# A change to a kernel

A Trainium2 kernel in raw Bass. Each change is traced through the code before it is run; then its result is given, and at the end why.

## The inputs

From the reference program:

~~~python
D_MODEL = 2048
BATCH = 1
SEQ = 256
DEPTH = 2
HEAD_DIM = 128
D_MIX = D_MODEL
N_HEADS_A = 10
N_HEADS_B = 6
N_HEADS_C = 8
N_HEADS_D = 8
IDX_HEADS = 16
IDX_DIM = 64
TOPK_MAX = 256
DILATED = ((128, 1), (512, 4), (2048, 16))
BLOCK = 128
ROPE_THETA = 10000.0
EPS = 1e-6
A_Q = N_HEADS_A * HEAD_DIM
IDX_Q = IDX_HEADS * IDX_DIM
B_W = N_HEADS_B * HEAD_DIM
C_W = N_HEADS_C * HEAD_DIM
D_W = N_HEADS_D * HEAD_DIM
SPLIT0 = (A_Q, HEAD_DIM, HEAD_DIM, IDX_Q, IDX_DIM, IDX_HEADS, B_W, B_W, B_W, D_MIX)
SPLIT1 = (C_W, C_W, C_W, D_W, D_W, D_W, N_HEADS_D, D_MIX)
IN0 = sum(SPLIT0)
IN1 = sum(SPLIT1)
F32 = jnp.float32
DEPTH_2 = 1
MIX_WIDTH = D_MODEL
NSA_HEADS = 8
NSA_KV_HEADS = 2
HEAD_DIM_2 = MIX_WIDTH // 2 // NSA_HEADS
NSA_WIDTH = NSA_HEADS * HEAD_DIM_2
GQA_GROUP = NSA_HEADS // NSA_KV_HEADS
KV_WIDTH = NSA_KV_HEADS * HEAD_DIM_2
ROPE_DIM = HEAD_DIM_2 // 4
ROPE_THETA_2 = 500000.0
CMP_LEN = 32
CMP_STRIDE = 16
CMP_HIDDEN = 2 * HEAD_DIM_2
SEL_LEN = 64
N_GATES = 3
def setup_inputs(seed=0):
    out = dict(first_inputs(seed))
    for name, value in second_inputs(seed + 1).items():
        if name != "x":
            out[name + "_2"] = value
    return out
def setup_inputs(seed=0):
    import zlib
    import numpy as np
    out = dict(_drawn_inputs(seed))
    spreads = {}
    factors = {'norm0': 3.512,
     'norm1': 4.839,
     'ff1_pre_g_2': 4.094,
     'ff1_post_g_2': 5.879,
     'mix_pre_g_2': 3.349,
     'mix_post_g_2': 13.265,
     'cmp_pos_k_2': 6.599,
     'nsa_gate_b_2': 46.309,
     'rg_b_a_2': 54.633,
     'rg_b_i_2': 40.988,
     'attn_out_g_2': 26.37,
     'rec_out_g_2': 26.669,
     'ff2_pre_g_2': 22.841,
     'ff2_post_g_2': 36.728,
     'ple_pre_g_2': 34.367,
     'ple_post_g_2': 25.248,
     'cmp_pos_v_2': 5.906,
     'conv_b_2': 4.946}
    for name, (base, spread) in spreads.items():
        noise = np.random.default_rng([zlib.crc32(name.encode()), seed]).standard_normal(out[name].shape)
        drawn = base * np.exp(spread * noise) if base else spread * noise
        out[name] = __import__('jax').numpy.asarray(drawn.astype(out[name].dtype))
    for name, factor in factors.items():
        out[name] = (out[name] * factor).astype(out[name].dtype)
    return out
~~~

## The kernel

This version passes the check below. Parts that the changes do not touch are left out, as marked.

~~~python
from contextlib import ExitStack
import numpy as np
import concourse.bass as bass
from concourse import mybir
F32 = mybir.dt.float32
F32R = mybir.dt.float32r
I32 = mybir.dt.int32
ACT = mybir.ActivationFunctionType
ALU = mybir.AluOpType
AX_X = mybir.AxisListType.X
P = 128
SEQ = 256
NT = SEQ // P
D = 2048
KC = D // P
BW = 512
UC = 4
UNIT = UC * BW
RAW = 4
PARTS = 2
DFF = 5632
FB = DFF // BW
# ... lines 23 to 65 left out
def build(nc, t):
    blocks = []
    def plan(w, c0, widths, chunks=KC):
        first = len(blocks)
        for width in widths:
            u = blocks[-1][0] + len(blocks[-1][4]) if blocks else 0
            blocks.append((u, w, c0, width, [(k, min(UC, chunks - k)) for k in range(0, chunks, UC)]))
            c0 += width
        return first
    def plan_other(units):
        blocks.append((blocks[-1][0] + len(blocks[-1][4]), None, 0, 0, [None] * units))
        return len(blocks) - 1
    L0_QKV = plan(t["w_in0"], 0, [BW] * 9 + [G0 - 9 * BW])
    L0_GATE = plan(t["w_in0"], G0, [BW] * 4)
    L0_OUT = plan(t["w_out0"], 0, [BW] * 4)
    L1_QKV = plan(t["w_in1"], 0, [BW] * 12)
    L1_GATE = plan(t["w_in1"], FL, [BW] * 3 + [260, 260])
    L1_OUT = plan(t["w_out1"], 0, [BW] * 4)
    FF1 = plan_other(12 * FB)
    MIX_REC = plan(t["w_in_2"], ZG, [BW] * 3 + [268, 268])
    MIX_QKV = plan(t["w_in_2"], 0, [BW] * 5)
    CMP = plan_other(4)
    plan_other(4)
    MIX_OUT = plan(t["w_out_2"], 0, [BW] * 4)
    FF2 = plan_other(12 * FB)
    PLE_GATE = plan(t["w_ple_gate_2"], 0, [BW] * 4)
    PLE_PROJ = plan(t["w_ple_proj_2"], 0, [BW] * 4, 2)
    N_UNITS = blocks[-1][0] + 1
    first_unit = [b[0] for b in blocks]
    pair_of, drains_before, drains = {}, {}, [0, 0]
    for b in range(len(blocks)):
        if b not in (FF1, FF2):
            pair_of[b] = sum(drains) % 2
            drains_before[b] = drains[pair_of[b]]
            drains[pair_of[b]] += 1
    block_of = {}
    for b, blk in enumerate(blocks):
        for n in range(len(blk[4])):
            block_of[blk[0] + n] = (b, n)
    turned_before, gained_before, n_turned, n_gained = {}, {}, 0, 0
    for name, steps, normed in (("n0", 8, True), ("y0", 8, False), ("n1", 8, True), ("y1", 8, False),
                                ("ff1", 8, True), ("h1", 2 * FB, False), ("mix", 8, True), ("attn", 4, True),
                                ("ff2", 8, True), ("h2", 2 * FB, False), ("ple", 8, True), ("p", 2, False)):
        turned_before[name], gained_before[name] = n_turned, n_gained
        n_turned += steps
        n_gained += steps if normed else 0
    with ExitStack() as ctx:
        def sb(name, shape, dt=F32):
            return ctx.enter_context(nc.sbuf_tensor(name, shape, dt))
# ... lines 115 to 123 stand in the diff
        ones = sb("ones", [P, P])
        causal = sb("causal", [P, 3 * P])
        other_mask = sb("other_mask", [P, 3 * P])
        upto = sb("upto", [P, NT, SEQ])
        rope128 = sb("rope128", [P, 2, NT, 64])
        rope64 = sb("rope64", [P, 2, NT, 32])
# ... lines 130 to 136 stand in the diff
        scaled = sb("scaled", [P, 2, BW])
        gained = sb("gained", [P, 2, UC, P])
        h_hi = sb("h_hi", [P, UC, SEQ], F32R)
        h_lo = sb("h_lo", [P, UC, SEQ], F32R)
        ps = ctx.enter_context(nc.psum_tensor("ps", [P, 8, BW], F32))
        z0 = z[:, 0:2 * W0].rearrange("p (t n) -> p t n", t=NT)
        z1 = z[:, 0:2 * W1].rearrange("p (t n) -> p t n", t=NT)
        z2 = z[:, 0:2 * W2].rearrange("p (t n) -> p t n", t=NT)
        rot_a, rot_b = z[:, 13984:14752], z[:, 14752:15520]
        ik_twice = z[:, 15520:15776].rearrange("p (t n) -> p t n", t=NT)
        grow = z[:, 12288:14336]
        out2 = z[:, 2048:6144].rearrange("p (t n) -> p t n", t=NT)
        silu = z[:, 0:1024].rearrange("p (t n) -> p t n", t=NT)
        hid = z[:, 1024:2048].rearrange("p (t n) -> p t n", t=NT)
        ple_gate = z[:, 6144:10240].rearrange("p (t n) -> p t n", t=NT)
        p_in = z[:, 10240:10752].rearrange("p (t n) -> p t n", t=NT)
        qkT = work[:, 0:1024].rearrange("p (b n) -> p b n", b=2)
        neg = work[:, 1024:1792].rearrange("p (b n) -> p b n", b=2)
        prob = work[:, 1792:2560].rearrange("p (b n) -> p b n", b=2)
        probT = work[:, 2560:2944]
        rest_a = work[:, 2944:3456]
        rest_b = work[:, 3456:3840]
        GAIN = {"n0": 0, "n1": 16, "ff1": 32, "mix": 48, "attn": 64, "rec": 72, "ff2": 80, "ple": 96}
        CONV, CONVB, BA, BI, LAM, INV, POSK, POSV = 112, 144, 152, 160, 168, 176, 192, 224
        m4sp = st[:, 0:8]
        ssq, root, rstd, half_rstd, half_square = (st[:, o:o + 2] for o in (8, 10, 12, 14, 28))
        output_rstd, first_rstd, next_factor, next_mean = (st[:, o:o + 2] for o in (30, 178, 180, 182))
        post_ssq, next_ssq, small = (st[:, o:o + 8].rearrange("p (t j) -> p t j", t=NT) for o in (336, 344, 184))
        ff_weighted = z[:, 6144:10240].rearrange("p (t n) -> p t n", t=NT)
        last_weighted = [z[:, o:o + 2 * BW].rearrange("p (t n) -> p t n", t=NT) for o in (0, 1024, 10752, 14336)]
        low = st[:, 16:20].rearrange("p (b n) -> p b n", b=2)
        total = st[:, 20:24].rearrange("p (b n) -> p b n", b=2)
        inv = st[:, 24:26]
        share = st[:, 26:28]
        neg_log_f = st[:, 32:48].rearrange("p (t h) -> p t h", t=NT)
        forget_b, gate_bias = st[:, 48:56], st[:, 56:80]
        nsa_gates = st[:, 80:128].rearrange("p (t h) -> p t h", t=NT)
        best8 = st[:, 128:144].rearrange("p (t n) -> p t n", t=NT)
        idx_w = st[:, 144:176].rearrange("p (t n) -> p t n", t=NT)
# ... lines 176 to 198 left out
        raw_landed = [sem(f"raw_landed_{j}") for j in range(RAW)]
        hi_ready = sem("hi_ready")
        parts_ready = sem("parts_ready")
        parts_used = sem("parts_used")
# ... lines 203 to 235 left out
        for b in range(len(blocks)):
            if b < L0_GATE or L1_QKV <= b < L1_GATE or MIX_REC <= b < CMP:
                drain_kind[b] = "copy"
            elif MIX_OUT <= b < FF2:
                drain_kind[b] = "output"
            elif b < L0_OUT or L1_GATE <= b < L1_OUT:
                gate_no[b] = len(gate_no) + 1
                drain_kind[b] = "gate"
            elif b < L1_QKV or L1_OUT <= b < FF1:
                drain_kind[b] = "residual"
            elif CMP <= b < MIX_OUT:
                drain_kind[b] = "gelu"
            elif PLE_GATE <= b < PLE_PROJ:
                drain_kind[b] = "tanh"
            elif b >= PLE_PROJ:
                drain_kind[b] = "gated"
        def place_of(b):
            _, _, c0, width, _ = blocks[b]
            if b < L0_OUT:
                return z0[:, :, c0:c0 + width]
            if L1_QKV <= b < L1_OUT:
                return z1[:, :, c0:c0 + width]
            if MIX_REC <= b < CMP:
                return z2[:, :, c0:c0 + width]
            if MIX_OUT <= b < FF2 or b >= PLE_PROJ:
                return out2[:, :, c0:c0 + width]
            if b >= PLE_GATE:
                return ple_gate[:, :, c0:c0 + width]
            return res[:, :, c0:c0 + width]
        def added_before(no):
            return no * (4 * FB + 1) + 1
        def summed(b):
            return ps[:, 2 * pair_of[b]:2 * pair_of[b] + 2, 0:blocks[b][3]]
        def each(eng, count, body):
            pairs = count // 2
            if pairs >= 3:
                with eng.Fori(0, pairs) as i:
                    for r in range(2):
                        body(i * 2 + r, i, r)
            else:
                for n in range(2 * pairs):
# ... lines 277 to 284 stand in the diff
            for pair in range(2):
                eng.wait_ge(drained[pair], drained_before(b, pair))
        jobs = []
        for h in range(10):
            jobs.append((z0, QA + h * HD, KA, VA, "sparse"))
        for h in range(6):
            jobs.append((z0, QB + h * HD, KB + h * HD, VB + h * HD, "dilated"))
        for h in range(8):
            jobs.append((z1, QC + h * HD, KCC + h * HD, VC + h * HD, "stick"))
        for h in range(8):
            jobs.append((z1, QD + h * HD, KD + h * HD, VD + h * HD, "forget"))
        for h in range(8):
            jobs.append((z2, ZQ + h * HD, ZKS + h // 4 * HD, ZVS + h // 4 * HD, "selected"))
            jobs.append((z2, ZQ + h * HD, ZKW + h // 4 * HD, ZVW + h // 4 * HD, "window"))
        beside = [1, 0] * 8 + [3] + [4] * 3 + [3] * 4 + [2] * 7 + [1] + [0] * 16
        def lagging(advance):
            held = [0]
            def before(n):
                if beside[n]:
                    advance(held[0])
            def after(n):
                if beside[n]:
                    advance(beside[n] - 1)
                else:
                    advance(held[0])
                held[0] = 1 if beside[n] else 0
            def flush():
                advance(held[0])
            return before, after, flush
        keys_of = (slice(0, P), slice(P, 3 * P))
        @block.sync
# ... lines 316 to 322 stand in the diff
            def load_block(b):
                u, w, c0, width, units = blocks[b]
                for g, (k0, n) in enumerate(units):
                    if b == L0_QKV:
                        if g == 0:
                            sp.dma_start(ident[:], t["ident"]).then_inc(first_landed, 16)
                            sp.dma_start(cols[:], t["cols"]).then_inc(first_landed, 16)
                        c = slice(g * BW, (g + 1) * BW)
                        sp.dma_start(res[:, :, c], t["x"][:, :, c]).then_inc(x_landed[g], 16)
                    j = (u + g) % RAW
                    load(u + g, j, slot(j, n, width),
                         w[k0 * P:(k0 + n) * P, c0:c0 + width].rearrange("(k p) n -> p k n", p=P), u < RAW)
            def load_run(b, count):
                u, w, c0, width, units = blocks[b]
                def body(n, i, r):
                    for j, (k0, m) in enumerate(units):
                        load(n * 4 + (u + j), j, slot(j, m, width),
                             w[k0 * P:(k0 + m) * P, bass.ds(n * BW + c0, BW)].rearrange("(k p) n -> p k n", p=P))
                each(sp, count, body)
            def load_ff(b, gate, up, down, then):
                u0 = first_unit[b]
                def gate_up(u, i):
                    for m, w in enumerate((gate, up)):
                        for j in range(4):
                            load(u + (4 * m + j), j, slot(j, UC, BW),
                                 w[j * BW:(j + 1) * BW, bass.ds(i * BW, BW)].rearrange("(k p) n -> p k n", p=P))
                def down4(u, i):
                    for j in range(4):
                        load(u + j, j, slot(j, UC, BW),
                             down[bass.ds(i * BW, BW), j * BW:(j + 1) * BW].rearrange("(k p) n -> p k n", p=P))
                gate_up(u0, 0)
                then()
                with sp.Fori(0, FB - 1) as i:
                    gate_up(i * 12 + (u0 + 8), i + 1)
                    down4(i * 12 + (u0 + 16), i)
                down4(u0 + 12 * FB - 4, FB - 1)
            def load_gain(row):
                sp.dma_start(grow, t["rows"][row:row + 1, :].to_broadcast([P, D])).then_inc(grow_landed, 16)
            load_block(L0_QKV)
# ... lines 362 to 367 left out
            sp.wait_ge(group_gated, 4)
            sp.dma_start(other_mask[:], t["strict"]).then_inc(strict_landed, 16)
# ... lines 370 to 372 left out
            for b in range(4):
                load_block(L1_OUT + b)
                if b == 0:
                    sp.wait_ge(group_gated, 8)
                    load_gain(0)
            def ff1_gain():
                sp.wait_ge(res_gained, 4)
                load_gain(1)
            load_ff(FF1, t["ff1_w_gate"], t["ff1_w_up"], t["ff1_w_down"], ff1_gain)
            for b in range(5):
                load_block(MIX_REC + b)
            sp.wait_ge(st_done, turned_before["mix"] + 8)
            for m, name in enumerate(("rg_w_a", "rg_w_i")):
                sp.dma_start(rg[:, m], t[name].rearrange("b i j -> i b j")).then_inc(mix_landed, 16)
            for m, name in enumerate(("cmp_k_w2", "cmp_v_w2")):
                sp.dma_start(cmp_w2[:, m], t[name].rearrange("(k p) n -> p k n", p=P)).then_inc(mix_landed, 16)
            for b in range(5):
                load_block(MIX_QKV + b)
            for m, name in enumerate(("cmp_k_w1", "cmp_v_w1")):
                for j in range(4):
                    load(first_unit[CMP] + 4 * m + j, j, raw[:, j, :].rearrange("p (l n) -> p l n", l=8),
                         t[name][j * 1024:(j + 1) * 1024, :].rearrange("(l p) n -> p l n", p=P))
            for b in range(4):
                load_block(MIX_OUT + b)
                if b == 0:
                    sp.wait_ge(st_scaled, 4)
                    load_gain(2)
            def ff2_gain():
                all_drained(sp, FF2)
                load_gain(3)
                sp.dma_start(p_in, t["p"]).then_inc(p_landed, 16)
            load_ff(FF2, t["ff2_w_gate"], t["ff2_w_up"], t["ff2_w_down"], ff2_gain)
            for b in range(4):
                load_block(PLE_GATE + b)
            sp.wait_ge(grow_used, 2)
            load_gain(4)
            for b in range(4):
                load_block(PLE_PROJ + b)
            for g in range(4):
                sp.wait_ge(res_updated, 24 + 2 * g + 2)
                c = slice(g * BW, (g + 1) * BW)
                sp.dma_start(t["out"][:, :, c], res[:, :, c]).then_inc(out_landed, 16)
            sp.wait_ge(out_landed, 64)
        CONSTANTS = (("causal", causal), ("dilated", other_mask), ("upto", upto),
                     ("rope128", rope128), ("rope64", rope64), ("cmp_ok", cmp_ok),
                     ("positions", position))
        @block.gpsimd
        def _(pool):
            for name, tile in CONSTANTS:
                shape = tile[:]
                if name in ("upto",):
                    shape = shape.rearrange("p t n -> p (t n)")
                if name.startswith("rope"):
                    shape = shape.rearrange("p c t n -> p (c t n)")
                pool.dma_start(shape, t[name]).then_inc(const_landed, 16)
            pool.dma_start(forget_b, t["b_f1"].to_broadcast([P, 8])).then_inc(const_landed, 16)
            pool.dma_start(gate_bias, t["nsa_gate_b"].to_broadcast([P, 24])).then_inc(const_landed, 16)
            nc.gpsimd.memset(ones[:], 1.0).then_inc(made["const_made"], 1)
            pool.wait_ge(group_gated, 8)
            nc.gpsimd.memset(out2, 0.0).then_inc(added, 1)
            pool.wait_ge(made["rec_out_squared"], 1)
            nc.gpsimd.memset(work[:, 0:2048], 0.0).then_inc(made["cmp_cleared"], 1)
            pool.wait_ge(res_updated, 16)
            nc.gpsimd.memset(out2, 0.0).then_inc(added, 1)
        ALL_CONST = 16 * (len(CONSTANTS) + 2)
        @block.tensor
        def _(pe):
# ... lines 440 to 447 stand in the diff
                        s = slice(tt * P, (tt + 1) * P)
                        nc.tensor.matmul(o, x[0][:, k0 + c, s], hi[:, c, 0:width], start=first and c == 0, stop=False)
                        nc.tensor.matmul(o, x[0][:, k0 + c, s], lo[:, c, 0:width], start=False, stop=False)
                        m = nc.tensor.matmul(o, x[1][:, k0 + c, s], hi[:, c, 0:width], start=False,
                                             stop=last and c == n - 1)
                m.then_inc(parts_used, 1)
            def advance(n, x=(x_hi, x_lo)):
                for _ in range(n):
                    u = at[0]
                    b, place = block_of[u]
                    _, _, _, width, units = blocks[b]
                    if place == 0 and drains_before[b]:
                        pe.wait_ge(drained[pair_of[b]], drains_before[b])
                    unit(u, u % RAW, *units[place], width, 2 * pair_of[b], place == 0, place == len(units) - 1, x)
                    at[0] += 1
            def run(b, count):
                u, _, _, width, units = blocks[b]
                def body(n, i, r):
                    pair = pair_of[b + r]
                    pe.wait_ge(drained[pair], i + drains_before[b + r])
                    for j, (k0, m) in enumerate(units):
                        unit(n * 4 + (u + j), j, k0, m, width, 2 * pair, j == 0, j == len(units) - 1)
                each(pe, count, body)
                at[0] = u + 4 * count
            def turn(name, s, chunks, r=None):
                r = s % 2 if r is None else r
                k = s + turned_before[name]
                if not isinstance(k, int) or k >= 2:
                    pe.wait_ge(st_done, k - 1)
                for c, chunk in enumerate(chunks):
                    m = nc.tensor.transpose(ps[:, 6 + r, c * P:(c + 1) * P], chunk, ident[:])
                m.then_inc(st_turned, 1)
            def turn_group(name, g, src, ready):
                for tt in range(NT):
                    ready(2 * g + tt)
                    turn(name, 2 * g + tt, [src(tt, g * UC + c) for c in range(UC)])
            def staged(name, g, groups=4):
                pe.wait_ge(st_done, turned_before[name] + 2 * min(g + 1, groups))
            def first_block(name, src, ready, next_unit, groups=4):
# ... lines 487 to 623 left out
            def first_gate_unit(b):
                def unit_of(g):
                    if g == 0:
                        pe.wait_ge(drained[1], drained_before(b, 1))
                    u = first_unit[b] + g
                    unit(u, u % RAW, g * UC, UC, BW, 2, g == 0, g == 3)
                return unit_of
            def feed_forward(b, no, hname):
                u0 = first_unit[b]
                h0 = no * FB
                a0 = added_before(no)
                def product(u, bank):
                    for j in range(4):
                        unit(u + j, j, j * UC, UC, BW, bank, j == 0, j == 3)
                def turn_hidden(i):
                    pe.wait_ge(hid_ready, i + (h0 + 1))
                    pe.wait_ge(added, i * 4 + a0)
                    for s in range(2):
                        turn(hname, i * 2 + s, [hid[:, s, c * P:(c + 1) * P] for c in range(UC)], s)
                def down(u, i):
                    pe.wait_ge(st_done, i * 2 + (turned_before[hname] + 2))
                    for j in range(4):
                        if j >= 2:
                            pe.wait_ge(added, i * 4 + (a0 + j - 1))
                        unit(u + j, j, 0, UC, BW, 4 + 2 * (j % 2), True, True, (h_hi, h_lo))
# ... lines 649 to 659 left out
            last_and_first_block("ff1", of_res, lambda s: pe.wait_ge(res_gained, s // 2 + 1), first_gate_unit(FF1))
            feed_forward(FF1, 0, "h1")
# ... lines 662 to 670 left out
                        i = nc.tensor.transpose(ps[:, 4 + b // 2, (b % 2) * SEQ + tt * P:(b % 2) * SEQ + (tt + 1) * P],
                                                z2[:, tt, c0 + b * P:c0 + (b + 1) * P], ident[:])
                return i
            turn_channels(ZX).then_inc(made["rec_x_turned"], 1)
            advance(2)
            pe.wait_ge(made["rec_padded"], 1)
            turn_channels(ZY).then_inc(made["rec_y_turned"], 1)
            advance(4)
            pe.wait_ge(made["rec_y_gelu"], 1)
            pe.wait_ge(made["rec_conv"], 1)
            pe.wait_ge(mix_landed, 64)
            for m, (done, free) in enumerate((("rec_r_product", None), ("rec_i_product", "rec_r_tanh"))):
                if free:
                    pe.wait_ge(made[free], 1)
                for b in range(LB):
                    i = nc.tensor.matmul(ps[:, 4 + b // 2, (b % 2) * SEQ:(b % 2 + 1) * SEQ], rg[:, m, b, :],
                                         by_block(r1)[:, b, :], start=True, stop=True)
                i.then_inc(made[done], 1)
                advance(2)
            advance(4)
            pe.wait_ge(made["rec_out_squared"], 1)
            for b in range(LB):
                i = nc.tensor.matmul(ps[:, 4, 0:SEQ], ones[:], by_block(r2)[:, b, :], start=b == 0, stop=b == LB - 1)
            i.then_inc(made["rec_summed"], 1)
            advance(2)
            pe.wait_ge(rotated, 3)
            pe.wait_ge(made["rec_norm_root"], 1)
            for m, c0 in enumerate((ZKC, ZVC)):
                for g in range(2):
                    for tt in range(NT):
                        i = nc.tensor.transpose(ps[:, 4 + m, g * SEQ + tt * P:g * SEQ + (tt + 1) * P],
                                                z2[:, tt, c0 + g * HD:c0 + (g + 1) * HD], ident[:])
                i.then_inc(made["cmp_turned"], 1)
            advance(2)
            xf = [x[:].rearrange("p k s -> p (k s)") for x in (x_hi, x_lo)]
            for m in range(2):
                b = CMP + m
                pe.wait_ge(made["cmp_lo"], m + 1)
                pe.wait_ge(drained[pair_of[b]], drains_before[b])
# ... lines 710 to 716 stand in the diff
                        nc.tensor.matmul(o, xf[0][:, c:c + 32], hi[:, l, :], start=j + l == 0, stop=False)
                        nc.tensor.matmul(o, xf[0][:, c:c + 32], lo[:, l, :], start=False, stop=False)
                        i = nc.tensor.matmul(o, xf[1][:, c:c + 32], hi[:, l, :], start=False, stop=j == 3 and l == 7)
                    i.then_inc(parts_used, 1)
            at[0] = first_unit[MIX_OUT]
            for m in range(2):
                pe.wait_ge(drained[pair_of[CMP + m]], drains_before[CMP + m] + 1)
                for k in range(2):
                    i = nc.tensor.transpose(ps[:, 6, 64 * m + 32 * k:64 * m + 32 * k + 32],
                                            cmp_hid[m][:, k * P:(k + 1) * P], ident[0:32, 0:32])
            i.then_inc(made["cmp_hid_turned"], 1)
            pe.wait_ge(made["cmp_hidT_ready"], 1)
            for k in range(2):
                nc.tensor.matmul(ps[:, 7, 0:32], cmp_w2[:, 0, k, :], cmp_hidT[0][:, 32 * k:32 * k + 32],
                                 start=k == 0, stop=k == 1)
            for g in range(2):
                for k in range(2):
                    i = nc.tensor.matmul(ps[0:NCMP, 7, P * (g + 1):P * (g + 2)],
                                         cmp_hidT[1][:, 32 * k + 16 * g:32 * k + 16 * g + NCMP], cmp_w2[:, 1, k, :],
                                         start=k == 0, stop=k == 1)
            i.then_inc(made["cmp_kv_made"], 1)
            pe.wait_ge(made["cmp_kv_ready"], 1)
            pe.wait_ge(rotated, 4)
            heads(32, 48)
            pe.wait_ge(made["cmp_weighted"], 1)
            pe.wait_ge(out_written, 48)
            for h in range(8):
                if h:
                    pe.wait_ge(made["cmp_p_copied"], h)
                for tt in range(NT):
                    c = 240 + (2 * h + tt) * NCMP
                    i = nc.tensor.transpose(ps[0:NCMP, 5, tt * P:(tt + 1) * P], rest_a[:, c:c + NCMP], ident[:])
                i.then_inc(made["cmp_p_turned"], 1)
                pe.wait_ge(made["cmp_p_copied"], h + 1)
                if h:
                    pe.wait_ge(made["cmp_added"], h)
                for tt in range(NT):
                    i = nc.tensor.matmul(ps[:, 6, tt * HD:(tt + 1) * HD], probT[0:NCMP, tt * P:(tt + 1) * P],
                                         cmp_v[0:NCMP, h // 4, :], start=True, stop=True)
                i.then_inc(made["cmp_mixed"], 1)
            pe.wait_ge(y_ready, 1)
            pe.wait_ge(made["rec_lo"], 1)
            first_block("attn", lambda tt, c: scaled[:, tt, c % UC * P:(c % UC + 1) * P],
                        lambda s: pe.wait_ge(st_scaled, s + 1), next_in_plan, 2)
            advance(12)
            first_block("ff2", of_res, updated(1), first_gate_unit(FF2))
            feed_forward(FF2, 1, "h2")
            first_block("ple", of_res, updated(2), next_in_plan)
            advance(12)
            pe.wait_ge(p_landed, 16)
            for s in range(2):
                turn("p", s, [p_in[:, s, c * P:(c + 1) * P] for c in range(2)])
            pe.wait_ge(st_done, turned_before["p"] + 2)
            advance(4, (h_hi, h_lo))
        @block.scalar
        def _(act):
            at = [0]
            chain = [0]
            norms = [0]
            def link(ins):
                chain[0] += 1
                ins.then_inc(act_chain, 1)
# ... lines 779 to 788 stand in the diff
            def split_next(u):
                if u < N_UNITS:
                    split_hi(u, u % RAW)
            def drain(b):
                kind = drain_kind[b]
                if kind == "residual":
                    act.wait_ge(drained[pair_of[b]], drains_before[b] + 1)
                    if b >= L1_OUT:
                        squares(res_block(b - L1_OUT), post_ssq, b - L1_OUT, first_squared)
                    else:
                        squares(res_block(b - L0_OUT), next_ssq, b - L0_OUT)
                if kind == "gated":
                    act.wait_ge(drained[pair_of[b]], drains_before[b] + 1)
                    squares([place_of(b)[:, tt] for tt in range(NT)], post_ssq, b - PLE_PROJ)
                if kind in ("residual", "gated"):
                    return
                act.wait_ge(parts_used, first_unit[b] + len(blocks[b][4]))
                if kind == "copy":
                    for tt in range(NT):
                        i = nc.scalar.activation(place_of(b)[:, tt], summed(b)[:, tt], ACT.Copy,
                                                 scale=rstd[:, tt:tt + 1])
                    i.then_inc(drained[pair_of[b]], 1)
                elif kind == "output":
                    j = b - MIX_OUT
                    squares([summed(b)[:, tt] for tt in range(NT)], post_ssq, j, output_squared)
                elif kind == "gate":
                    skip = 8 if b == L1_GATE else 0
                    for tt in range(NT):
                        if skip:
                            nc.scalar.activation(place_of(b)[:, tt, 0:skip], summed(b)[:, tt, 0:skip], ACT.Copy,
                                                 scale=rstd[:, tt:tt + 1])
                        i = nc.scalar.activation(place_of(b)[:, tt, skip:], summed(b)[:, tt, skip:], ACT.Tanh,
                                                 scale=half_rstd[:, tt:tt + 1])
                    i.then_inc(gate_tanh, 1)
                elif kind == "tanh":
                    for tt in range(NT):
                        i = nc.scalar.activation(place_of(b)[:, tt], summed(b)[:, tt], ACT.Tanh,
                                                 scale=half_rstd[:, tt:tt + 1])
                    i.then_inc(drained[pair_of[b]], 1)
# ... lines 828 to 830 left out
            def squares(rows, sums, j, done=None):
# ... lines 832 to 834 left out
                if done is None:
# ... lines 836 to 839 left out
            def mean_of(sums, scale, bias, dst):
                for tt in range(NT):
                    link(nc.scalar.activation(small[:, tt, :], sums[:, tt, :], ACT.Copy, scale=scale, bias=bias / 4,
# ... lines 843 to 849 left out
            def advance(n, held=False):
                for _ in range(n):
                    u = at[0]
                    if not held:
                        split_next(u + PARTS)
                    b, place = block_of[u]
                    if place == len(blocks[b][4]) - 1:
                        drain(b)
                    at[0] += 1
            def run(b, count, zz, c0):
                u = first_unit[b]
                def body(n, i, r):
                    splits(n * 4 + (u + 2), 2, 4)
                    pair = pair_of[b + r]
                    act.wait_ge(parts_used, n * 4 + (u + 4))
                    for tt in range(NT):
                        k = nc.scalar.activation(zz[:, tt, bass.ds(n * BW + c0, BW)], ps[:, 2 * pair + tt, :],
                                                 ACT.Copy, scale=rstd[:, tt:tt + 1])
# ... lines 868 to 870 left out
            def rms(src, n):
                for tt in range(NT):
                    link(nc.scalar.activation(work[:, 0:n], src(tt), ACT.Square, accum_out=ssq[:, tt:tt + 1]))
                link(nc.scalar.activation(root, ssq, ACT.Copy, scale=1.0 / n, bias=EPS))
# ... lines 875 to 887 left out
            def hi_group(name, g, gain=True):
                for s in (2 * g, 2 * g + 1):
                    dst = x_hi[:, g * UC:(g + 1) * UC, (s % 2) * P:(s % 2 + 1) * P]
                    if gain:
                        act.wait_ge(st_gained, gained_before[name] + s + 1)
                        nc.scalar.activation(dst, gained[:, s % 2], ACT.Copy).then_inc(st_hi, 1)
                    else:
                        act.wait_ge(st_turned, turned_before[name] + s + 1)
                        nc.scalar.activation(dst, ps[:, 6 + s % 2, :].rearrange("p (k n) -> p k n", k=UC),
                                             ACT.Copy).then_inc(st_hi, 1)
# ... lines 898 to 924 left out
            def copy_qk(n):
# ... lines 926 to 929 left out
                if kind == "forget":
# ... lines 931 to 933 left out
                    for tt in range(NT):
                        nc.scalar.activation(rest_a[:, tt * SEQ:(tt + 1) * SEQ], upto[:, tt, :], ACT.Copy,
                                             scale=neg_log_f[:, tt, h:h + 1])
                nc.scalar.activation(qkT[:, n % 2, :], ps[:, 7, :], ACT.Copy).then_inc(qk_copied, 1)
# ... lines 938 to 976 left out
            def copy_idx(p):
# ... lines 978 to 980 left out
                if p == 0:
                    nc.scalar.activation(probT[:, 0:SEQ], ps[:, 7, SEQ:2 * SEQ], ACT.Copy)
                nc.scalar.activation(qkT[:, p % 2, 0:SEQ], ps[:, 7, 0:SEQ], ACT.Copy).then_inc(idx_copied, 1)
# ... lines 984 to 1031 left out
            def feed_forward(b, no, hname):
                u0 = first_unit[b]
                h0 = no * FB
                def hidden_hi(i):
                    for s in range(2):
                        act.wait_ge(st_turned, i * 2 + (turned_before[hname] + s + 1))
                        nc.scalar.activation(h_hi[:, :, s * P:(s + 1) * P],
                                             ps[:, 6 + s, :].rearrange("p (k n) -> p k n", k=UC),
                                             ACT.Copy).then_inc(st_hi, 1)
                def gate_tanhs(u, i):
                    act.wait_ge(parts_used, u + 4)
                    if not isinstance(i, int) or i or h0:
# ... lines 1044 to 1066 left out
            feed_forward(FF1, 0, "h1")
# ... lines 1068 to 1076 left out
            nc.scalar.activation(r_pad[:, :, 3:3 + SEQ], four(), ACT.Copy).then_inc(made["rec_padded"], 1)
# ... lines 1078 to 1102 left out
            link(nc.scalar.activation(r0[:, 0:SEQ], ps[:, 4, 0:SEQ], ACT.Copy, scale=1.0 / LRU, bias=EPS))
# ... lines 1104 to 1106 left out
            for m in range(2):
                act.wait_ge(made["cmp_summed"], m + 1)
                nc.scalar.activation(xf[:, 1024 * m:1024 * (m + 1)], cmp_x[m], ACT.Copy).then_inc(made["cmp_hi"], 1)
            advance(2)
            act.wait_ge(made["rec_ready"], 1)
            nc.scalar.activation(x_hi[:, LB:2 * LB, :], by_block(r1), ACT.Copy).then_inc(made["rec_hi"], 1)
# ... lines 1113 to 1116 left out
            for m in range(2):
                i = nc.scalar.activation(cmp_hidT[m], ps[:, 6, 64 * m:64 * m + 64], ACT.Copy)
            i.then_inc(made["cmp_hidT_ready"], 1)
            act.wait_ge(made["cmp_kv_made"], 1)
            nc.scalar.activation(cmp_kT, ps[:, 7, 0:32], ACT.Copy)
            nc.scalar.activation(cmp_v[0:NCMP], ps[0:NCMP, 7, P:3 * P].rearrange("p (g n) -> p g n", g=2),
                                 ACT.Copy).then_inc(made["cmp_kv_ready"], 1)
# ... lines 1124 to 1126 left out
            for h in range(8):
                act.wait_ge(made["cmp_p_turned"], h + 1)
                if h:
                    act.wait_ge(made["cmp_mixed"], h)
                nc.scalar.activation(probT[0:NCMP, 0:SEQ], ps[0:NCMP, 5, 0:SEQ],
                                     ACT.Copy).then_inc(made["cmp_p_copied"], 1)
            act.wait_ge(y_ready, 1)
            rms(lambda tt: o_attn[:, tt, :], LRU)
            act.wait_ge(rstd_ready, norms[0])
            for g in range(2):
                for tt in range(NT):
                    if g:
                        act.wait_ge(st_turned, turned_before["attn"] + tt + 1)
                    nc.scalar.activation(scaled[:, tt, :], o_attn[:, tt, g * BW:(g + 1) * BW], ACT.Copy,
                                         scale=rstd[:, tt:tt + 1]).then_inc(st_scaled, 1)
                hi_group("attn", g)
            advance(15)
            advance(1, held=True)
            output_root(1.0 / D, EPS)
            first_block("ff2", norm=updated_norm(1), held=True)
            feed_forward(FF2, 1, "h2")
            first_block("ple", norm=updated_norm(2), held=True)
            advance(12)
            for s in range(2):
                act.wait_ge(st_turned, turned_before["p"] + s + 1)
                nc.scalar.activation(h_hi[:, 0:2, s * P:(s + 1) * P],
                                     ps[:, 6 + s, 0:2 * P].rearrange("p (k n) -> p k n", k=2),
                                     ACT.Copy).then_inc(st_hi, 1)
            advance(4)
            output_root(1.0 / D, 4 * EPS)
        @block.vector
        def _(dve):
            at = [0]
            chain = [0]
            norms = [0]
            V = nc.vector
            def link(ins):
                chain[0] += 1
                ins.then_inc(dve_chain, 1)
# ... lines 1166 to 1173 stand in the diff
                    split_lo(u + k, (j0 + k) % RAW)
            def drain(b):
                kind = drain_kind[b]
                done = lambda: dve.wait_ge(parts_used, first_unit[b] + len(blocks[b][4]))
                if kind == "residual":
                    done()
                    V.scalar_tensor_tensor(place_of(b), summed(b), 0.5, place_of(b), ALU.mult,
                                           ALU.add).then_inc(drained[pair_of[b]], 1)
                elif kind == "output":
                    done()
                    dve.wait_ge(grow_landed, 48)
                    j = b - MIX_OUT
                    dve.wait_ge(output_squared, j + 1)
                    V.tensor_tensor(place_of(b), summed(b), gain_row(j), ALU.mult).then_inc(drained[pair_of[b]], 1)
                elif kind == "gate":
                    skip = 8 if b == L1_GATE else 0
                    dve.wait_ge(gate_tanh, gate_no[b])
                    V.scalar_tensor_tensor(place_of(b)[:, :, skip:], place_of(b)[:, :, skip:], 1.0,
                                           summed(b)[:, :, skip:], ALU.add, ALU.mult).then_inc(drained[pair_of[b]], 1)
                elif kind == "gated":
                    done()
                    c0, width = blocks[b][2:4]
                    V.scalar_tensor_tensor(place_of(b), ple_gate[:, :, c0:c0 + width], 1.0, summed(b), ALU.add,
                                           ALU.mult).then_inc(drained[pair_of[b]], 1)
                    dve.wait_ge(drained[pair_of[b]], drains_before[b] + 1)
                    dve.wait_ge(grow_landed, 80)
                    j = b - PLE_PROJ
                    V.tensor_tensor(last_weighted[j], place_of(b), gain_row(j),
                                    ALU.mult)
            def gain_row(j):
                return grow[:, j * BW:(j + 1) * BW].unsqueeze(1).to_broadcast([P, NT, BW])
            def split_next(u):
                if u < N_UNITS:
                    split_lo(u, u % RAW)
            def advance(n, held=False):
                for _ in range(n):
                    u = at[0]
                    if not held:
                        split_next(u + PARTS)
                    b, place = block_of[u]
                    if place == len(blocks[b][4]) - 1:
                        drain(b)
                    at[0] += 1
            def run(b, count):
                u = first_unit[b]
                each(dve, count, lambda n, i, r: splits(n * 4 + (u + 2), 2, 4))
                at[0] = u + 4 * count
            def reciprocal_root(dst=None):
                norms[0] += 1
                dve.wait_ge(root_ready, norms[0])
                if dst is not None:
# ... lines 1225 to 1230 left out
            def lo_group(name, g, gain=True, between=None):
                banks = [ps[:, 6 + tt, :].rearrange("p (k n) -> p k n", k=UC) for tt in range(NT)]
                if gain:
                    for tt in range(NT):
                        dve.wait_ge(st_turned, turned_before[name] + 2 * g + tt + 1)
                        column = cols[:, GAIN[name] + g * UC:GAIN[name] + (g + 1) * UC]
                        V.tensor_tensor(gained[:, tt], banks[tt], column.unsqueeze(2).to_broadcast([P, UC, P]),
# ... lines 1238 to 1240 left out
                for tt in range(NT):
                    dve.wait_ge(st_hi, turned_before[name] + 2 * g + tt + 1)
                    c = (slice(None), slice(g * UC, (g + 1) * UC), slice(tt * P, (tt + 1) * P))
# ... lines 1244 to 1283 left out
            def rotate(zz, tt, c0, n, step, half, cos, sin, last=None):
# ... lines 1285 to 1292 left out
                if last is None:
# ... lines 1294 to 1486 left out
            def feed_forward(b, no, hname):
                u0 = first_unit[b]
                h0 = no * FB
                def hidden_lo(i):
                    for s in range(2):
                        dve.wait_ge(st_hi, i * 2 + (turned_before[hname] + s + 1))
                        V.tensor_tensor(h_lo[:, :, s * P:(s + 1) * P],
                                        ps[:, 6 + s, :].rearrange("p (k n) -> p k n", k=UC),
                                        h_hi[:, :, s * P:(s + 1) * P].bitcast(F32), ALU.subtract).then_inc(st_done, 1)
                def product(u, i):
# ... lines 1497 to 1500 left out
                    dve.wait_ge(parts_used, u + 8)
# ... lines 1502 to 1505 left out
                def down_added(u, i, j):
                    dve.wait_ge(parts_used, u + (j + 1))
# ... lines 1508 to 1535 left out
            feed_forward(FF1, 0, "h1")
# ... lines 1537 to 1540 left out
            link(V.tensor_copy(pos_f, position[:]))
# ... lines 1542 to 1751 left out
~~~

## The check

Each version is built for the chip and then run in the instruction-level simulator with its race detector on. The run must end, and the outputs must be finite and agree with the reference within bounds. A version can fail by a data race, a semaphore race, a deadlock, NaN or inf, wrong values, a read of memory that it has not written, or a refusal by the build. The simulator fills memory that was never written with NaN and refuses most reads of bytes that still belong to an earlier tile.

## Change 1, to the kernel above

~~~diff
--- before.py
+++ after.py
@@ -115,9 +115,10 @@
         def sem(name):
             return ctx.enter_context(nc.semaphore(name))
         res = sb("res", [P, NT, D])
+        with nc.sbuf_tensor("w_lo", [P, RAW, UNIT], F32R) as w_lo:
+            pass
         raw = sb("raw", [P, RAW, UNIT])
-        w_hi = sb("w_hi", [P, PARTS, UNIT], F32R)
-        w_lo = sb("w_lo", [P, PARTS, UNIT], F32R)
+        w_hi = sb("w_hi", [P, RAW, UNIT], F32R)
         x_hi = sb("x_hi", [P, KC, SEQ], F32R)
         x_lo = sb("x_lo", [P, KC, SEQ], F32R)
         ident = sb("ident", [P, P])
@@ -130,7 +131,7 @@
         cols = sb("cols", [P, 256])
         st = sb("st", [P, 416])
         cmp_ok = sb("cmp_ok", [P, 8 * NT * NCMP])
-        position = sb("position", [P, NT], I32)
+        position = sb("position", [P, 16], I32)[:, 0:NT]
         z = sb("z", [P, 2 * W1])
         with nc.sbuf_tensor("work", [P, 4096], F32) as work:
             pass
@@ -277,8 +278,12 @@
                     body(n, n // 2, n % 2)
             for n in range(2 * pairs, count):
                 body(n, n // 2, n % 2)
-        def unit_size(u):
-            return 2 * BW if isinstance(u, int) and u >= first_unit[PLE_PROJ] else UNIT
+        def landed_part(tile, u, j):
+            b, place = block_of[u] if isinstance(u, int) else (FF1, 0)
+            chunk = blocks[b][4][place]
+            if chunk is None:
+                return tile[:, j, :]
+            return tile[:, j, :].rearrange("p (k n) -> p k n", k=UC)[:, 0:chunk[1], 0:blocks[b][3]]
         def drained_before(b, pair):
             return sum(1 for x in pair_of if x < b and pair_of[x] == pair)
         def all_drained(eng, b):
@@ -316,7 +321,7 @@
         def _(sp):
             def load(u, j, dst, src, first=False):
                 if not first:
-                    sp.wait_ge(parts_ready, u - (RAW - 1))
+                    sp.wait_ge(parts_used, u - (RAW - 1))
                 sp.dma_start(dst, src).then_inc(raw_landed[j], 16)
             def slot(j, chunks, width):
                 return raw[:, j, :].rearrange("p (k n) -> p k n", k=UC)[:, 0:chunks, 0:width]
@@ -440,8 +445,8 @@
             at = [0]
             def unit(u, j, k0, n, width, bank, first, last, x=(x_hi, x_lo)):
                 pe.wait_ge(parts_ready, u + 1)
-                hi = w_hi[:, j % PARTS, :].rearrange("p (k n) -> p k n", k=UC)
-                lo = w_lo[:, j % PARTS, :].rearrange("p (k n) -> p k n", k=UC)
+                hi = w_hi[:, j, :].rearrange("p (k n) -> p k n", k=UC)
+                lo = w_lo[:, j, :].rearrange("p (k n) -> p k n", k=UC)
                 for c in range(n):
                     for tt in range(NT):
                         o = ps[:, bank + tt, 0:width]
@@ -710,7 +715,7 @@
                 for j in range(4):
                     u = first_unit[b] + j
                     pe.wait_ge(parts_ready, u + 1)
-                    hi, lo = (w[:, j % PARTS, :].rearrange("p (l n) -> p l n", l=8) for w in (w_hi, w_lo))
+                    hi, lo = (w[:, j, :].rearrange("p (l n) -> p l n", l=8) for w in (w_hi, w_lo))
                     for l in range(8):
                         c = 1024 * m + (8 * j + l) * 32
                         o = ps[0:32, 2 * pair_of[b], 0:256]
@@ -779,10 +784,7 @@
                 act.wait_ge(act_chain, chain[0])
             def split_hi(u, j):
                 act.wait_ge(raw_landed[j], u * 4 + (16 - 4 * j))
-                if not isinstance(u, int) or u >= PARTS:
-                    act.wait_ge(parts_used, u - (PARTS - 1))
-                n = unit_size(u)
-                nc.scalar.activation(w_hi[:, j % PARTS, 0:n], raw[:, j, 0:n], ACT.Copy).then_inc(hi_ready, 1)
+                nc.scalar.activation(landed_part(w_hi, u, j), landed_part(raw, u, j), ACT.Copy).then_inc(hi_ready, 1)
             def splits(u, j0, n):
                 for k in range(n):
                     split_hi(u + k, (j0 + k) % RAW)
@@ -1166,8 +1168,7 @@
                 dve.wait_ge(dve_chain, chain[0])
             def split_lo(u, j):
                 dve.wait_ge(hi_ready, u + 1)
-                n = unit_size(u)
-                V.tensor_tensor(w_lo[:, j % PARTS, 0:n], raw[:, j, 0:n], w_hi[:, j % PARTS, 0:n].bitcast(F32),
+                V.tensor_tensor(landed_part(w_lo, u, j), landed_part(raw, u, j), landed_part(w_hi, u, j).bitcast(F32),
                                 ALU.subtract).then_inc(parts_ready, 1)
             def splits(u, j0, n):
                 for k in range(n):
~~~

### Trace

1. The hunks in order.
   - Allocation: `w_lo` is declared `[P, RAW, UNIT]` in a `with` that closes at once, directly before `raw`. `w_hi` grows from 2 slots to 4.
   - `position` becomes a 2-column slice of a 16-column tensor.
   - `unit_size` is replaced by `landed_part`, which slices a slot to the chunks and width of its block.
   - `load` waits on `parts_used` instead of `parts_ready`, with the same value `u - 3`.
   - `unit` and the CMP products index `w_hi`/`w_lo` by `j` instead of `j % PARTS`.
   - `split_hi` loses its `parts_used` wait. Both splits use `landed_part`.

2. Addresses. The closed `with` frees 4*2048*4 = 32768 bytes per partition, and `raw` asks for 32768 next. The existing `work` block uses the same idiom: 4096 floats, followed by `scaled`, `gained`, `h_hi` and `h_lo`, 1024 floats each. So `w_lo` slot j should occupy exactly the bytes of `raw` slot j, and `split_lo` works in place.

3. Space in bytes.
   - Before: raw 32768 + hi 16384 + lo 16384 = 65536. After: 32768 + 32768 = 65536.
   - `position` grows from 8 to 64.
   - `res` 16384, splits 65536, `x_hi` and `x_lo` 32768: 114688.
   - `ident`, `ones`, masks, `upto`, ropes: 512+512+1536+1536+2048+1024+512 = 7680, giving 122368.
   - `cols` 1024, `st` 1664, `cmp_ok` 960 with NCMP 15, `position` 64: 126080.
   - `z`, with W1 = 6144+8+2048 = 8200, is 65600: 191680. The work region's 16384 brings 208064.
   - The Trainium skill's SBUF page leaves about 208 KiB = 212992 usable. About 4.9 KB remains, and growth is only 56 bytes. The names and sizes in the left-out part are inferred only for W1 and NCMP.

4. Does the in-place subtraction read bytes already destroyed? `V.tensor_tensor(landed_part(w_lo, u, j), landed_part(raw, u, j), landed_part(w_hi, u, j).bitcast(F32), ALU.subtract)` has output and first input with identical patterns, so each element is read before its own result is stored. It is fp32 `tensor_tensor`. The VectorE page gives that op no 2-port mode, so no half runs ahead of the other. The other reader of `raw` is `split_hi`, and `dve.wait_ge(hi_ready, u + 1)` puts its completion first.

5. Who protects `raw` slot j from the next DMA? Unit 4, slot 0: SP waits `parts_used >= 1`. PE increments that on the last matmul of unit 0, issued after `parts_ready >= 1`, which DVE raises after `hi_ready >= 1`. Thus the copy, the subtraction and all three matmul terms of unit 0 precede the overwrite. Unit 7, slot 3 waits for 4, meaning units 0 to 3. The last unit N-1 waits for N-4, covering unit N-5 in the same slot. The old wait on `parts_ready` would not have covered PE's reading of the alias; the new one does.

6. Is `w_hi` now unprotected, with `parts_used, u - (PARTS - 1)` gone? `split_hi(4, 0)` waits `raw_landed[0] >= 4*4+16 = 32`, the full second increment of 16. That DMA was issued only after `parts_used >= 1`. PE's reading of slot 0 for unit 0 is therefore finished, as is DVE's. For a middle trip, u = 101, j = 1: wait 404+12 = 416 = 26*16, and units 1, 5, ..., 101 are 26 loads. For u = 0 to 3 the slots are fresh. The chain covers it.

7. Can two increments meet one wait on `raw_landed[j]`? The load of u+4 requires `parts_used >= u+1`, reached only after ACT passed its wait for u. One load per slot is in flight, so partial increments cannot mix.

8. PE indexing. In `unit`, `j` is `u % RAW` or 0..3 inside loops that begin on multiples of four. ACT and DVE write slot `(j0 + k) % RAW`: `splits(n*4 + (u+2), 2, 4)` gives slots 2,3,0,1 for units u+2..u+5. Writers and readers agree. In CMP, `w[:, j, :]` as eight chunks of 256 is the full 2048 columns, and the loads fill all of them.

9. Does `landed_part` cover every column read? For a width of 268 it gives `[P, 4, 268]`, the same slice as `slot(j, n, width)`, and PE reads `hi[:, c, 0:width]`. PLE_PROJ units have (0, 2), so 2 by 512, and PE runs c = 0,1. FF and CMP chunks are None, giving the full slot. An integer u from a run tail resolves through `block_of`, which holds both `plan_other(4)` blocks. `split_next` guards `u < N_UNITS`.

10. A symbolic u is treated as a full slot. Could its last trip reach a narrow block? L0_QKV has nine blocks of 512, then one of about 336. If a run covers blocks 1 to 8, its last trip splits block 9's units 0 and 1 with the full pattern. The extra columns then hold an older unit's finite low part. They were written long before, are ordered by the chain in step 5, and PE reads only `0:width`. No NaN or unwritten read results.

11. Deadlock by the stricter SP wait? At `advance` for unit u, ACT splits u+2. Its load needs `parts_used >= u-1`, weaker than ACT's former own wait of u+1. SP's other transfers need checking, since SP is in order.
   - `ff1_gain` follows eight loads, the last needing `parts_used >= u0+4`. The four gate units need no row-1 gain.
   - `rg` and `cmp_w2` follow MIX_REC's 20 units, the last needing F+16. PE waits `mix_landed` only after transposing ZY, whose columns end that block group; its exact wait is left out.
   - `load_gain(0)` follows L1_OUT's first four units, needing only the gate units used. Gating of y1 needs those anyway.
   - `load_gain(2)` follows MIX_OUT's first four, needing all CMP units used; `st_scaled` 4 comes later and needs no further weight.
   - `load_gain(4)` needs PLE_GATE progress and `grow_used` 2, and its consumer is the PLE_PROJ drain.

   None of these loops back on itself in the printed lines.

12. `position` as an access pattern: `tile[:]` and `position[:]` both still give `[P, 2]`, int32. The DMA fills both columns, and `pos_f` reads the same two.

13. Operand legality: ACT and DVE take 3-D SBUF patterns starting at partition 0, with offsets a multiple of 4 bytes. `w_lo` remains F32R and is written through that name by DVE before PE reads it, although a DMA put F32 in the same bytes earlier. `work`'s overlap with `h_hi` already mixes the types this way.

14. Weighing: the riskiest new access is `w_lo` written over `raw` while SP refills slots. It is closed by `sp.wait_ge(parts_used, u - (RAW - 1))`, which also replaces ACT's removed wait through `raw_landed`. Remaining doubt lies in left-out lines that might name `unit_size` or the old slots. The forecast is a pass.

Verdict before the run: it passes the check (chance of passing: 86 in 100).

### Result

The version passed the check. It also gave the right result on a Trainium2 chip.

## Why change 1 passed

A near version read memory that it had not written, or went out of bounds:

~~~text
RuntimeError: Attempt to read data for sbuf tensor raw (id: 8) accessed memory that's potentially conflicting with
  - w_lo (line 118, 
~~~

From that version to this one:

~~~diff
--- before.py
+++ after.py
@@ -279,6 +279,10 @@
             for n in range(2 * pairs, count):
                 body(n, n // 2, n % 2)
-        def unit_size(u):
-            return 2 * BW if isinstance(u, int) and u >= first_unit[PLE_PROJ] else UNIT
+        def landed_part(tile, u, j):
+            b, place = block_of[u] if isinstance(u, int) else (FF1, 0)
+            chunk = blocks[b][4][place]
+            if chunk is None:
+                return tile[:, j, :]
+            return tile[:, j, :].rearrange("p (k n) -> p k n", k=UC)[:, 0:chunk[1], 0:blocks[b][3]]
         def drained_before(b, pair):
             return sum(1 for x in pair_of if x < b and pair_of[x] == pair)
@@ -781,6 +785,5 @@
             def split_hi(u, j):
                 act.wait_ge(raw_landed[j], u * 4 + (16 - 4 * j))
-                n = unit_size(u)
-                nc.scalar.activation(w_hi[:, j, 0:n], raw[:, j, 0:n], ACT.Copy).then_inc(hi_ready, 1)
+                nc.scalar.activation(landed_part(w_hi, u, j), landed_part(raw, u, j), ACT.Copy).then_inc(hi_ready, 1)
             def splits(u, j0, n):
                 for k in range(n):
@@ -1166,6 +1169,5 @@
             def split_lo(u, j):
                 dve.wait_ge(hi_ready, u + 1)
-                n = unit_size(u)
-                V.tensor_tensor(w_lo[:, j, 0:n], raw[:, j, 0:n], w_hi[:, j, 0:n].bitcast(F32),
+                V.tensor_tensor(landed_part(w_lo, u, j), landed_part(raw, u, j), landed_part(w_hi, u, j).bitcast(F32),
                                 ALU.subtract).then_inc(parts_ready, 1)
             def splits(u, j0, n):
~~~

The easiest break is the in-place split: `w_lo` lies on the bytes of `raw`. DVE writes a slot's low parts over the loaded weights, so those bytes then belong to `w_lo` until the next DMA fills them as `raw`. For a narrow block that DMA goes through `[:, 0:chunks, 0:width]`. The last block of `L0_QKV` is 336 wide, so 176 of every 512 columns are not refilled.

The near version read `raw[:, j, 0:n]`, with `unit_size` giving 2048 columns for every unit before `PLE_PROJ`. It thus read gaps last written as `w_lo`. The message says so: a read of `raw` "potentially conflicting with" `w_lo`. Likely the first such block is the 336-wide one; the message names no unit.

This version reads `tile[:, j, :].rearrange("p (k n) -> p k n", k=UC)[:, 0:chunk[1], 0:blocks[b][3]]`, exactly what `slot` loads. The deciding rule is the checker's refusal of bytes that still belong to another tile, seen in the message. The refill order is kept by `sp.wait_ge(parts_used, u - (RAW - 1))`, from the code: PE has finished with the slot before SP overwrites it. PE reads only `0:width`, so harm from the near version's extra columns on a chip is unlikely (not run).

The trace in hindsight. The forecast was right. Steps 5 and 6 closed the refill order, and step 9 matched the slices to `slot`, but only for what PE reads; that the old full read would be refused was not seen.

Step 10 is false in "No NaN or unwritten read results": in its supposed case the extra columns belong to `w_lo`, and the read through `raw` is refused, finite contents or not, as the near version's message shows. It also rested on a guessed run range in left-out lines. The pass settles that no symbolic split meets such stale columns.

Step 3's total of 208064 holds with its inferred `W1` and `NCMP`. The pass also settles the doubts over space, the left-out waits in step 11 and left-out uses of `unit_size` in step 14.

To carry over. When a tile is laid over a load buffer and written in place, check that each later read through the buffer's name covers only what the latest DMA refilled, narrow blocks and look-ahead loop trips included. Check also that the refill waits for the last reader of the overlaid tile.
